# A change to a kernel

A Trainium2 kernel in raw Bass. Each change is traced through the code before it is run; then its result is given, and at the end why.

## The inputs

From the reference program:

~~~python
D_MODEL = 1024
BATCH = 1
SEQ = 256
DEPTH = 2
DEC_BATCH = 8
DEC_SEQ = 1
PAST_LEN = 2048
PAGE_SIZE = 128
N_META = 16
D_A = D_MODEL // 2
S5_GROUP = 16
S5_GROUPS = D_A // S5_GROUP
S5_STATE = 64
DT_MIN = 1e-3
DT_MAX = 1e-1
D_B = D_MODEL // 2
RW_HEAD = 64
RW_HEADS = D_B // RW_HEAD
LORA_W = 64
LORA_A = 64
LORA_G = 128
GN_EPS = 64e-5
P_RW = 3 * D_B + LORA_W + LORA_A + LORA_G
P_IN = D_A + P_RW + 2 * D_MODEL
D_FF = 2816
N_EXPERTS = 8
TOP_K = 2
D_EXPERT = 3584
N_DENSE = (DEPTH + 1) // 2
N_MOE = DEPTH // 2
RMS_EPS = 1e-6
kernel_name = 'hybrid_gated_s5_rwkv7_moe_step'
~~~

The reference program's inputs, by name, type and shape:

~~~text
x_prompt: float32 [1, 256, 1024]
x_sample: float32 [8, 1, 1024]
state_s5_re: float32 [2, 8, 32, 64]
state_s5_im: float32 [2, 8, 32, 64]
state_rwkv: float32 [2, 8, 8, 64, 64]
state_shift: float32 [2, 8, 1792]
meta_tokens: float32 [16, 1024]
norm_mix: float32 [2, 1024]
w_in: float32 [2, 1024, 4352]
s5_lam_re: float32 [2, 32, 64]
s5_lam_im: float32 [2, 32, 64]
s5_log_dt: float32 [2, 32]
s5_b_re: float32 [2, 32, 64, 16]
s5_b_im: float32 [2, 32, 64, 16]
s5_c_re: float32 [2, 32, 16, 64]
s5_c_im: float32 [2, 32, 16, 64]
s5_d: float32 [2, 512]
s5_glu1: float32 [2, 512, 1024]
s5_glu2: float32 [2, 512, 1024]
rw_mu: float32 [2, 1792]
rw_w0: float32 [2, 512]
rw_w_up: float32 [2, 64, 512]
rw_a0: float32 [2, 512]
rw_a_up: float32 [2, 64, 512]
rw_g_up: float32 [2, 128, 512]
rw_k_k: float32 [2, 512]
rw_k_a: float32 [2, 512]
rw_r_k: float32 [2, 8, 64]
rw_gn_g: float32 [2, 512]
rw_gn_b: float32 [2, 512]
rw_w_bo: float32 [2, 512, 1024]
w_out: float32 [2, 1024, 1024]
norm_ffn: float32 [2, 1024]
ffn_w1: float32 [1, 1024, 2816]
ffn_w3: float32 [1, 1024, 2816]
ffn_w2: float32 [1, 2816, 1024]
moe_router: float32 [1, 1024, 8]
moe_w1: float32 [1, 8, 1024, 3584]
moe_w3: float32 [1, 8, 1024, 3584]
moe_w2: float32 [1, 8, 3584, 1024]
norm_final: float32 [1024]
~~~

## The kernel

This version passes the check below. Parts that the changes do not touch are left out, as marked.

~~~python
import math
from contextlib import ExitStack
import numpy as np
import concourse.bass as bass
from concourse import mybir
ALU = mybir.AluOpType
ACT = mybir.ActivationFunctionType
AX = mybir.AxisListType
F32 = mybir.dt.float32
I32 = mybir.dt.int32
U32 = mybir.dt.uint32
F32R = mybir.dt.float32r
P = 128
DEPTH = 2
D = 1024
DC = D // P
N_META = 16
TP = 272
NS = 8
T = TP + NS
# ... lines 21 to 25 left out
NK = TP // L4
LEVELS = 8
XW = 1 + NK + NS
# ... lines 29 to 33 left out
PIN = DA + PRW + 2 * D
CIN = PIN // P
DFF = 2816
# ... lines 37 to 48 stand in the diff
FIRST_CHUNK = TP % CH
CHUNKS = [slice(FIRST_CHUNK + CH * c, FIRST_CHUNK + CH * (c + 1)) for c in range(TP // CH)]
NCH = len(CHUNKS)
# ... lines 52 to 67 left out
SLOT = 2048
RING = 7
WIN_TILES = [2] * 15 + [1] * 4
S_WIN, S_GLU, S_WBO, S_WOUT = len(WIN_TILES), 4, 2, 4
# ... lines 72 to 79 stand in the diff
PV = {}
_at = 0
for _n, _w in (("norm_mix", DC), ("norm_ffn", DC), ("d", CA), ("mu", CR), ("w0", CB), ("a0", CB),
# ... lines 83 to 87 left out
TWO_PI = 2 * math.pi
C1 = 6.28125
C2 = float(np.float32(TWO_PI - C1))
# ... lines 91 to 110 stand in the diff
        def sb(name, shape, dt=F32):
            return ctx.enter_context(nc.sbuf_tensor(name, shape, dt))
        def sem(name):
            return ctx.enter_context(nc.semaphore(name))
        arena = sb("arena", [P, 29472])
        arena_at = nc.sbuf_base - 4 * 29472
        def half(name, at, *shape):
            return nc.alloc_sbuf_tensor_at(name, [P, *shape], F32R, offset=arena_at + 4 * at).ap()
        ring = sb("ring", [P, RING, SLOT])
        ring_at = nc.sbuf_base - 4 * RING * SLOT
# ... lines 121 to 123 left out
        ident = sb("ident", [P, P])
        before = sb("before", [P, P])
# ... lines 126 to 147 left out
        token_i, row_i = sb("token_i", [P, 1], I32), sb("row_i", [P, NJ], I32)
        ids = sb("ids", [P, 10])
        pools = [ctx.enter_context(nc.psum_tensor(f"bank{i}", [P, 512], F32)) for i in range(8)]
        def ar(at, *shape):
            n = 1
            for s in shape:
                n *= s
            v = arena[:, at:at + n]
            if len(shape) == 1:
                return v
            names = "abcd"[:len(shape)]
            return v.rearrange(f"p ({' '.join(names)}) -> p {' '.join(names)}",
                               **{k: s for k, s in zip(names[1:], shape[1:])})
# ... lines 161 to 196 left out
        fw_hi = [half(f"fw_hi{i}", at, SLOT) for i, at in enumerate((23232, 25280, 27328, 0))]
        route = ar(14560, 12, 3, E)
        w_lo = [nc.alloc_sbuf_tensor_at(f"w_lo{i}", [P, SLOT], F32R, offset=ring_at + 4 * SLOT * i).ap() for i in range(RING)]
        he = ar(12288, DC, CAP)
        chosen, place = (ar(14336 + 30 * i, 3, E + 2) for i in range(2))
        table = ar(14400, 3, E + 2, 3)
        w_col, w_slot = ar(14496, 3, 3), ar(14508, NJ)
        row_f = ar(14512, NJ)
        h_tok, y_got = ar(14848, 3, D), ar(14848, 3, 2, D)
# ... lines 206 to 213 stand in the diff
                 "y5_done", "lora_ps", "lora_in", "lora_out", "exps", "z_ready", "kk_sq", "kk_ps", "kk_norm", "cum_ready",
                 "bonus_in", "bonus_ps", "bonus_out", "fm_ready", "glu_ps", "glu_value_ps", "glu_sig", "glu_out",
                 "tok_ps", "tok_out", "s_tok_ps", "s_tok_out",
# ... lines 217 to 223 left out
                 "count_out", "sel_ready", "rows_stored", "list_out", "row_scaled", "row_out", "got", "y_cleared", "y_row_out", "y_last_out", "y_row_stored", "y_loaded", "y_sum", "gt_ps", "he_out",
                 "st_ps", "st_out", "sel_ps", "sel_out", "eup_silu", "eup_act", "et_ps", "et_out", "em_ps",
# ... lines 226 to 234 stand in the diff
            return slot(MIX_AT[l] + S_WIN - HELD + 1 + i)
        def unit(u_, engine):
            return S[f"unit{u_}_{engine}"]
        def room(l, unit, i, n=1):
            k = ROOM * unit + i
            if unit < 2:
                at = held(l, k // 8)[:, k % 8 * 256:(k % 8 + n) * 256]
            else:
                k -= 2 * ROOM
                at = ar(4480 + 256 * k if k < 8 else 7840 + 256 * (k - 8), 256 * n)
            return at.rearrange("p (f t) -> p f t", f=CB * n)
        def tokens(l, m, j):
            k = 2 * ROOM + 2 * j
            if m:
                at = ar(13056 + 512 * j, 512)
            else:
                at = held(l, k // 8)[:, k % 8 * 256:(k % 8 + 2) * 256]
# ... lines 252 to 275 left out
        def _(sp):
            sp.dma_start(lam[:], a["lam"]).then_inc(S["lam_in"], 16)
            sp.dma_start(ones[:], a["ones"]).then_inc(S["ones_in"], 16)
            for i in range(2):
                q = slice(4 * i, 4 * i + 4)
                sp.dma_start(x[:, q], a["x"][:, q]).then_inc(S[f"x_in{i}"], 16)
            for t, n in FIRST:
                sp.dma_start(t[:], a[n]).then_inc(S["first_in"], 16)
            for s in range(RING):
                sp.dma_start(ring[:, s, :], a["wstream"][s]).then_inc(slot_in[s], 16)
# ... lines 286 to 305 stand in the diff
                sp.dma_start(a["y"][:, q], h[:, q, N_META:T]).then_inc(S["y_stored"], 16)
            sp.wait_ge(S["y_stored"], 64)
        @block.gpsimd
        def _(pool):
            def gather(i):
                pool.wait_ge(S["rows_stored"], 48)
                pool.wait_ge(S["list_out"], i + 1)
                pool.indirect_dma_start(h_got[0:CAP], None, a["tokens"], bass.IndirectOffsetOnAxis(token_i[0:CAP, 0:1].bitcast(U32), 0))\
                    .then_inc(S["got"], 16)
            def scatter(i):
                pool.wait_ge(S["y_cleared"], 16 * (i // E + 1))
                pool.wait_ge(S["y_row_out"], i + 1)
# ... lines 318 to 322 left out
            def one_pass(p):
# ... lines 324 to 330 left out
                pool.wait_ge(S["y_row_stored"], 16 * NJ * (i0 + E))
                for m, (t0, nt) in enumerate(M_TILES):
                    q = slice(CAP + 2 * (t0 - N_META), CAP + 2 * (t0 - N_META + nt))
                    pool.dma_start(y_got[0:nt, m], a["parts"][q].rearrange("(t j) d -> t j d", j=2)).then_inc(S["y_loaded"], 16)
            def next_pass(p):
                pool.wait_ge(S["y_loaded"], p * 48)
                pool.dma_start(a["parts"][CAP:Y_ROWS], a["zeros"]).then_inc(S["y_cleared"], 16)
                one_pass(p)
            for l in range(DEPTH):
# ... lines 340 to 346 left out
                if l == 0:
                    pool.dma_start(a["parts"][CAP:Y_ROWS], a["zeros"]).then_inc(S["y_cleared"], 16)
# ... lines 349 to 375 left out
        def _(pe):
            def mm(out, lhsT, rhs, start=True, stop=True, **k):
                return nc.tensor.matmul(out, lhsT, rhs, start=start, stop=stop, **k)
            def products(out, pairs, done, release=False):
                for i, (w, r) in enumerate(pairs):
                    ins = mm(out, w, r, i == 0, i == len(pairs) - 1)
                    if i == 0 and release:
                        ins.then_inc(S["weights_used"], 1)
                if done is not None:
                    ins.then_inc(S[done], 1)
            def give_back():
                pe.nop().then_inc(S["weights_used"], 1)
            def arrived(n):
                pe.wait_ge(slot_in[n % RING], 16 * (n // RING + 1))
            def norm(i):
                for c in range(DC):
                    pe.wait_ge(S["norm_sq"], DC * i + c + 1)
                    last = mm(pools[0][:, 0:wide(i >= 3)], ones[:], squares(i)[:, c, own(i >= 3)], c == 0, c == DC - 1)
                    if c == 0 and i in (1, 3):
                        last.then_inc(S["weights_used"], 1)
                last.then_inc(S["norm_ps"], 1)
            def proj_tile(l, n, at):
# ... lines 398 to 403 left out
                if n == 0:
                    for k in range(DC):
                        pe.wait_ge(S["h_ready"], 2 * l * DC + k + 1)
                        last = mm(pools[0][:, 0:T], w[:, j, k, :], h[:, k, :], k == 0, k == DC - 1)
                        if k == 0 and l:
                            last.then_inc(S["weights_used"], 1)
# ... lines 410 to 434 left out
            def inputs(l, half_):
# ... lines 436 to 440 left out
                for i in range(2):
                    aa = 2 * half_ + i
                    for c in range(2):
                        at = (2 * i + c) * (NK + NS)
# ... lines 445 to 453 left out
            def y5_tile(l, aa):
# ... lines 455 to 466 left out
                for i in range(L4):
                    lo, n = (i * NK, NK) if i < 3 else (3 * NK, NK + NS)
                    for c in range(2):
                        for b in range(4):
                            j = 4 * aa + b
                            src = xs[:, j, c, 0:NK] if i < 3 else xs[:, j, c, 1:XW]
# ... lines 473 to 475 left out
            def glu_half(l, n, c):
                s = MIX_AT[l] + S_WIN + n // 2
                bank = glu_bank(n, c)
# ... lines 479 to 543 left out
            def s_tokens(l, j):
                bank = 5
# ... lines 546 to 549 left out
                src = (z[:, 8:12, :], beta_e, chi_e)[j]
# ... lines 551 to 578 left out
            def s_state(l):
# ... lines 580 to 586 left out
                for f in range(CB):
                    for par in range(2):
                        last = mm(pools[7][half_(par), f * N:(f + 1) * N], s_tok[1][t, f, par, :], s_u[t, f, par, :],
                                  False, True, skip_group_check=True)
# ... lines 591 to 616 left out
            def token_rows(l, m, j):
                bank = ((5, 5, 5), (1, 3, 5))[m][j]
# ... lines 619 to 626 left out
                src = (z[:, 8:12, :], beta_e, chi_e)[j]
# ... lines 628 to 755 left out
            def samples_rows(l, i):
# ... lines 757 to 761 left out
                for j, row in enumerate((0, 32)):
                    for f in range(CB):
                        src = (sm[:, f, :, 0], z[:, 8 + f, TP:T], beta_e[:, f, TP:T], chi_e[:, f, TP:T])[2 * i + j]
# ... lines 765 to 873 left out
            def finish_rwkv(l):
                pe.wait_ge(S["o_out"], 2 * (l + 1))
                pe.wait_ge(S["so_out"], CB * (l + 1))
                pe.nop().then_inc(S["weights_used"], S_GLU + HELD - 1)
# ... lines 878 to 916 left out
            def mix(l):
                norm(2 * l)
                at, n = [], 0
# ... lines 920 to 946 left out
            def split_products(out, w, r, start, stop, release=False):
                (wh, wl), (rh, rl) = w, r
                first = mm(out, wh, rh, start, False)
                if release:
                    first.then_inc(S["weights_used"], 1)
# ... lines 952 to 986 left out
            def routing():
# ... lines 988 to 1003 left out
                for m, (t0, nt) in enumerate(M_TILES):
                    o = pools[2][0:nt, m * E:(m + 1) * E]
                    for mp in range(m):
                        mm(o, ones[:, 0:nt], chosen[:, mp, 1:E + 1], mp == 0, False)
                    mm(o, before[0:nt, 0:nt], chosen[0:nt, m, 1:E + 1], m == 0, True)
                for m, (t0, nt) in enumerate(M_TILES):
                    last = mm(pools[2][:, 3 * E:4 * E], ones[0:nt, :], chosen[0:nt, m, 1:E + 1], m == 0, m == 2)
                last.then_inc(S["count_ps"], 1)
            def turn_gathered(k):
                for half_ in range(2):
# ... lines 1014 to 1020 stand in the diff
                if n == 0:
                    pe.wait_ge(S["y_sum"], k * 3 + 3)
# ... lines 1023 to 1029 stand in the diff
                return slice(GT * k, GT * k + GT)
            def combine_last(k):
                pe.wait_ge(S["sel_out"], k * NJ + NJ)
                pe.wait_ge(S["y_last_out"], k + 1)
                pe.wait_ge(S["em_out"], k * 2 * DC + DC)
                for half_ in range(2):
                    for j in range(NJ):
                        for c in range(4):
                            last = mm(pools[LAST_BANKS[half_][c]][:, 0:TM], y_row[quarter(c), j, half_ * P:(half_ + 1) * P],
                                      sel_t[quarter(c), j, :], j == 0, j == NJ - 1)
# ... lines 1040 to 1046 stand in the diff
                    last.then_inc(S["sel_ps"], 1)
            def list_slots(i):
                pe.wait_ge(S["sel_ready"], i + 1)
# ... lines 1050 to 1112 stand in the diff
                with pe.Fori(0, E - 1) as e:
                    expert(e + i0)
                expert(i0 + (E - 1), p)
                combine_last(p)
            def experts():
# ... lines 1118 to 1121 left out
                with pe.If(npass > 1):
                    with pe.Fori(1, npass) as p:
# ... lines 1124 to 1135 left out
        def _(ac):
            def fn(out, in_, func, **k):
                return nc.scalar.activation(out, in_, func, **k)
            def ffn_rounded(n):
                k = FFN_AT + n
                ac.wait_ge(slot_in[k % RING], 16 * (k // RING + 1))
                fn(fw_hi[n % 4], slot(k), ACT.Identity).then_inc(S["ffn_hi"], 1)
            def norm(i):
# ... lines 1144 to 1158 left out
                fn(rstd[:, 0, own(i >= 3)], pools[0][:, 0:wide(i >= 3)], ACT.Sqrt, scale=1.0 / D, bias=eps[:, 0:1]).then_inc(S["norm_rt"], 1)
            def proj_out(l, n):
                ac.wait_ge(S["proj_ps"], CIN * l + n + 1)
                src = pools[n % 3][:, 0:T]
# ... lines 1163 to 1174 left out
            def inputs(l, half_):
                ac.wait_ge(S["f_ps"], 2 * l + half_ + 1)
                for b in range(4):
                    src = pools[4 + b][:, 0:4 * (NK + NS)].rearrange("p (a c k) -> p a c k", a=2, c=2)
                    fn(xs[:, 8 * half_ + b:8 * half_ + b + 5:4, :, 1:XW], src, ACT.Identity).then_inc(S["f_out"], 1)
            def mix(l):
# ... lines 1181 to 1202 left out
                for i in range(3):
                    for f in range(CB):
                        k = 4 * i + f
                        ac.wait_ge(S["lora_ps"], 3 * CB * l + k + 1)
                        src = pools[4 + k % 4][:, 0:T]
# ... lines 1208 to 1225 left out
                fn(kr[:, :, 1, :], cum, ACT.Exp, scale=-math.exp(-0.5)).then_inc(S["exps"], 1)
                ac.wait_ge(S["exps"], 3 * l + 1)
                fn(beta_e, chi_e, ACT.Exp, scale=-math.exp(-0.5)).then_inc(S["exps"], 1)
                fn(kr[:, :, 0, :], cum_x, ACT.Exp, scale=-math.exp(-0.5)).then_inc(S["exps"], 1)
# ... lines 1230 to 1239 left out
                fn(rstd[:, 0, own(l)], pools[4][:, 0:wide(l)], ACT.Sqrt, scale=1.0 / N, bias=eps[:, 1:2]).then_inc(S["o_std"], 1)
            def copied(done, of, n, out, in_):
                ac.wait_ge(of, n)
                fn(out, in_, ACT.Identity).then_inc(done, 1)
# ... lines 1244 to 1286 left out
            def outputs(l, m):
                ac.wait_ge(S["o_ps"], 2 * l + m + 1)
                for c in range(2):
                    fn(o_t[:, :, CHUNKS[2 * m + c]], quad(4 * m + 1 + 2 * c, 1), ACT.Identity).then_inc(S["o_act"], 1)
# ... lines 1291 to 1356 left out
            def ffn():
                norm(1)
                for g in range(DC // 2):
                    ac.wait_ge(S["h_ready"], DC + 2 * g + 2)
                    fn(h_hi[:, 2 * g:2 * g + 2], h_f[:, 2 * g:2 * g + 2], ACT.Identity).then_inc(S["h_hi_out"], 1)
                for n in range(AHEAD, S_FUP + S_FDOWN + AHEAD):
                    m = n - AHEAD
                    if m < CF:
                        ac.wait_ge(S["up_ps"], m + 1)
                        fn(silu_s[:, m % 2, :], pools[2 * (m % 2)][:, 0:T], ACT.Silu).then_inc(S["up_silu"], 1)
                    if n < S_FUP + S_FDOWN:
                        if n >= 4:
                            ac.wait_ge(S["weights_used"], FFN_AT + n - 3)
                        ffn_rounded(n)
                    if m < CF:
                        ac.wait_ge(S["act_ready"], m + 1)
                        fn(act_hi[:, m, :], act_f[:, m % 2, :], ACT.Identity).then_inc(S["act_hi_out"], 1)
            def routing():
                norm(3)
                for m, (t0, nt) in enumerate(M_TILES):
                    for half_ in range(2):
                        n = 2 * m + half_
                        ac.wait_ge(S["ht_ps"], n + 1)
                        fn(h_tok[0:nt, m, 512 * half_:512 * half_ + 512], pools[4 + n % 4][0:nt, :], ACT.Identity)\
                            .then_inc(S["ht_out"], 1)
                    ac.wait_ge(S["ht_out"], 2 * m + 2)
                    ac.dma_start(a["tokens"][t0 - N_META:t0 - N_META + nt], h_tok[0:nt, m]).then_inc(S["rows_stored"], 16)
                ac.wait_ge(S["gates_in"], 1)
                fn(route[:, 6, :, 0:2], route[:, 5, :, 0:2], ACT.Sigmoid).then_inc(S["gates_out"], 1)
            def used(i, n):
                ac.wait_ge(S["weights_used"], i * S_EXPERT + (S_DENSE + n))
# ... lines 1388 to 1427 stand in the diff
                    expert(e + i0)
                expert(i0 + (E - 1), p)
# ... lines 1430 to 1436 stand in the diff
                ac.wait_ge(S["n_ready"], 1)
                npass = ac.value_load(n_int[0:1, 0:1], min_val=1, max_val=3)
                with ac.If(npass > 1):
                    with ac.Fori(1, npass) as p:
# ... lines 1441 to 1454 left out
        def _(dve):
# ... lines 1456 to 1563 left out
            def scan(l):
# ... lines 1565 to 1578 left out
                for k, src, dst, n in levels:
# ... lines 1580 to 1582 left out
                    t0, t1 = (t[:, :, :, 0:n] for t in scan_t)
# ... lines 1584 to 1591 left out
                v.nop().then_inc(S["scan_done"], 1)
# ... lines 1593 to 1599 left out
            def mix(l):
# ... lines 1601 to 1696 left out
                v.nop().then_inc(S["x_ready"], 1)
# ... lines 1698 to 1911 left out
            def ffn():
# ... lines 1913 to 1915 left out
                at = PV["norm_ffn"][0]
# ... lines 1917 to 1948 left out
                v.nop().then_inc(S["x_ready"], 1)
            def routing():
# ... lines 1951 to 1954 left out
                v.tensor_copy(row_i[:], ids[:, 6:6 + NJ]).then_inc(S["row_out"], 1)
# ... lines 1956 to 1979 left out
                for m in range(3):
                    stt(out=table[:, m, 1:E + 1, 2], in0=route[:, 8, m], scalar=ids[:, 3 + m:4 + m], in1=table[:, m, 1:E + 1, 2],
                        op0=ALU.mult, op1=ALU.add)
                    ins = ts(table[:, m, 1:E + 1, 1], table[:, m, 1:E + 1, 1], ids[:, m:m + 1], None, ALU.mult)
# ... lines 1984 to 1991 left out
                dve.wait_ge(S["count_ps"], 1)
                for m, (t0, nt) in enumerate(M_TILES):
# ... lines 1994 to 2000 stand in the diff
                step(ts(route[:, 11, 0, 2:3], route[:, 11, 0, 0:1], 2 * CAP + 0.5, None, ALU.is_gt))
                step(tt(route[:, 11, 0, 1:2], route[:, 11, 0, 1:2], route[:, 11, 0, 2:3], ALU.add))
                v.tensor_copy(n_int[:], route[:, 11, 0, 1:2]).then_inc(S["n_ready"], 1)
            def select(e):
                for m, (t0, nt) in enumerate(M_TILES):
                    v.tensor_scalar(sel[0:nt, m, :], iota[0:nt, 0:CAP], place[0:nt, m, bass.ds(e, 1)],
                                    chosen[0:nt, m, bass.ds(e, 1)], ALU.is_equal, ALU.mult)
# ... lines 2008 to 2018 stand in the diff
                dve.wait_ge(S["y_loaded"], p * 48 + 48)
                for m, (t0, nt) in enumerate(M_TILES):
                    v.tensor_tensor(y_got[0:nt, m, 0], y_got[0:nt, m, 0], y_got[0:nt, m, 1], ALU.add).then_inc(S["y_sum"], 1)
            def combined(k, n, chunk, bank):
                dve.wait_ge(S["em_ps"], k * 2 * DC + (n + 1))
# ... lines 2024 to 2054 stand in the diff
                tokens_out(i0)
                if first:
                    count_passes()
                    dve.wait_ge(S["n_ready"], 1)
                    passes.append(dve.value_load(n_int[0:1, 0:1], min_val=1, max_val=3))
                with dve.Fori(0, E - 1) as e:
# ... lines 2061 to 2065 left out
            def experts():
                one_pass(0, 0, True)
                npass = passes[0]
                with dve.If(npass > 1):
                    with dve.Fori(1, npass) as p:
                        v.tensor_scalar(place, place, float(CAP), None, ALU.subtract).then_inc(S["place_moved"], 1)
                        dve.wait_ge(S["place_moved"], p)
                        one_pass(p, p * E)
                v.memset(w_slot, 0.0).then_inc(S["x_ready"], 1)
# ... lines 2075 to 2106 left out
def _slot(parts):
    out = np.zeros((P, SLOT), np.float32)
    at = 0
# ... lines 2110 to 2116 left out
def _stream(i):
    slots = []
    for l in range(DEPTH):
        n = 0
        cols = [*range(CA, CA + CR), *range(CA), *range(CA + CR, CIN)]
        for k in WIN_TILES:
            slots.append(_slot([_tile(i["w_in"][l], c) for c in cols[n:n + k]]))
            n += k
        for n in range(0, DC, 2):
            slots.append(_slot([_tile(i[w][l], n + j) for j in range(2) for w in ("s5_glu1", "s5_glu2")]))
        for n in range(0, DC, 4):
            slots.append(_slot([_tile(i["rw_w_bo"][l], n + j) for j in range(4)]))
        for n in range(0, DC, 2):
            slots.append(_slot([_tile(i["w_out"][l], n + j) for j in range(2)]))
        if l == 0:
            for n in range(CF):
                slots.append(_slot([_tile(i[w][0], n) for w in ("ffn_w1", "ffn_w3")]))
            blocks = [_tile(i["ffn_w2"][0], n)[:, k] for n in range(DC) for k in range(CF)]
            for b in range(0, len(blocks), 16):
# ... lines 2136 to 2152 stand in the diff
    a["pv"] = np.concatenate([_cols(i[names[k]].reshape(DEPTH, -1)) for k in PV], 2)
    a["nfin"] = _cols(i["norm_final"])
    def states(v):
        return _cols(v.reshape(DEPTH, G5 * S5P)).reshape(P, DEPTH * JT)
    a["lam"] = np.stack([states(i["s5_lam_re"]), states(i["s5_lam_im"]),
                         states(np.repeat(i["s5_log_dt"][:, :, None], S5P, 2))], 1)
    a["x0"] = np.stack([_cols(i[k].reshape(DEPTH, NS, -1)).transpose(0, 1, 3, 2) for k in ("state_s5_re", "state_s5_im")], 2)
    a["s0"] = i["state_rwkv"].reshape(DEPTH, NS, CB, 2, N, N).transpose(0, 3, 5, 2, 1, 4).reshape(DEPTH, P, CB, NS, N)
    a["shift0"] = _cols(i["state_shift"]).transpose(0, 1, 3, 2)
    a["router"] = i["moe_router"][0].reshape(DC, P, E).transpose(1, 0, 2)
# ... lines 2163 to 2184 left out
def kernel(**inputs):
# ... lines 2186 to 2193 left out
    a["parts"] = nc.dram_tensor("parts_dram", (Y_ROWS, D), F32, kind="Internal").ap()
# ... lines 2195 to 2197 left out
~~~

## The check

Each version is built for the chip and then run in the instruction-level simulator with its race detector on. The run must end, and the outputs must be finite and agree with the reference within bounds. A version can fail by a data race, a semaphore race, a deadlock, NaN or inf, wrong values, a read of memory that it has not written, or a refusal by the build. The simulator fills memory that was never written with NaN and refuses most reads of bytes that still belong to an earlier tile.

## Change 1, to the kernel above

~~~diff
--- before.py
+++ after.py
@@ -37,12 +37,15 @@
 CF = DFF // P
 E = 8
 DE = 3584
-FW = 512
-NG = DE // FW
 CAP = 96
 GT = 32
 NJ = CAP // GT
-WC = FW // 4
+NQ = P // GT
+SG = 2
+WC = DE // SG // NQ
+NB = DE // NQ // P
+SB = (3, 4)
+DQ = D // NQ
 TM = T - N_META
 M_TILES = [(N_META, 128), (N_META + 128, 128), (TP, NS)]
 CH = 64
@@ -72,8 +75,11 @@
 S_MIX = S_WIN + S_GLU + S_WBO + S_WOUT
 S_FUP, S_FDOWN = CF, DC * CF // 16
 S_DENSE = 2 * S_MIX + S_FUP + S_FDOWN
-S_EXPERT = 6 * NG
-assert S_DENSE % RING == 0 and S_EXPERT % RING == 0
+ESLOT = NQ * WC
+ERING = RING * SLOT // ESLOT
+S_UP, S_DOWN = 2 * SG * DC, DE * D // P // ESLOT
+S_EXPERT = S_UP + S_DOWN
+assert S_DENSE % RING == 0 and S_EXPERT % ERING == 0 and S_DOWN * ESLOT * P == DE * D
 MIX_AT = [0, S_MIX + S_FUP + S_FDOWN]
 FFN_AT = S_MIX
 AHEAD = 3
@@ -91,20 +97,18 @@
 C3 = TWO_PI - C1 - C2
 ROUND = 12582912.0
 PI_IN = 3.1415925
-def expert_slots():
-    order = []
-    for g in range(NG):
-        order += [("w1", g, 0), ("w1", g, 1), ("w3", g, 0), ("w3", g, 1)]
-        if g >= 2:
-            order += [("w2", g - 2, 0), ("w2", g - 2, 1)]
-    return order + [("w2", g, i) for g in (NG - 2, NG - 1) for i in range(2)]
-ORDER = expert_slots()
-SLOT_OF = {k: n for n, k in enumerate(ORDER)}
-assert len(ORDER) == S_EXPERT
-TURN = {SLOT_OF["w3", g, 1] + 2: g for g in range(NG)}
-TURN_SEL, LIST, TURN_GATHERED = 10, 14, SLOT_OF["w3", NG - 1, 1]
-COMBINE = {28 + i: (2 * i, 2 * i + 1) for i in range(4)}
-LAST_BANKS = ((0, 1, 6, 7), (2, 3, 4, 5))
+def up_slot(s, kind, q):
+    return (2 * s + kind) * DC + q
+def down_at(c, q):
+    b = NQ * c + q
+    n = ESLOT // DQ
+    return S_UP + b // n, b % n * DQ
+LIST = up_slot(0, 1, 4)
+TURN_0 = up_slot(1, 0, 2)
+TURN_1, TURN_SEL, TURN_GATHERED = 6, 8, 12
+COMBINE = {16 + i: (2 * i, 2 * i + 1) for i in range(4)}
+LISTED = DQ
+LAST_BANKS = ((3, 4, 5, 0), (1, 2, 6, 7))
 Y_ROWS = CAP + 2 * TM
 def build(nc, a, debug=None):
     with ExitStack() as ctx:
@@ -206,8 +210,8 @@
         sel, sel_t = ar(20992, 3, CAP), ar(21280, NJ, TM)
         h_got = ar(22080, D)
         y_row = ar(23104, NJ, D // 4)
-        act_e, sil_e = ar(23872, NJ * P), ar(24256, NJ * P)
-        at = ar(24640, 2, NJ, P)
+        act_e, sil_e = ar(0, NJ, SG * WC), ar(2688, NJ, WC)
+        at = ar(4032, NB, NJ, P)
         names = ["x_in0", "x_in1", "ones_in", "first_in", "consts", "small_w", "s0_in", "shift_out", "s5_copied", "s5_out", "rw_out", "y_stored",
                  "norm_sq", "norm_ps", "norm_rt", "h_ready", "x_ready", "disc_exp", "disc_ang",
                  "proj_ps", "proj_out", "place_moved", "lam_in", "bpow_out", "cpow_out", "bl_ps", "bl_out", "g_ps", "g_out", "f_ps", "f_out", "scan_done", "y5_ps", "y5_mix",
@@ -226,9 +230,14 @@
                  "em_out", "weights_used", "dve_step", "n_ready"]
         S = {n: sem(n) for n in names}
         slot_in = [sem(f"slot_in{i}") for i in range(RING)]
+        eslot_in = slot_in + [sem(f"eslot_in{i}") for i in range(RING, ERING)]
+        eslot_from = [16 * S_DENSE // RING] * RING + [0] * (ERING - RING)
         block = ctx.enter_context(nc.Block())
         def slot(n):
             return ring[:, n % RING, :]
+        rooms = ring.rearrange("p r n -> p (r n)")
+        def eslot(n):
+            return rooms[:, n % ERING * ESLOT:n % ERING * ESLOT + ESLOT]
         def squares(i):
             return sq_2 if i == 2 else sq
         def held(l, i):
@@ -286,20 +295,28 @@
                 if s == 1:
                     for t, n in CONSTS:
                         sp.dma_start(t[:], a[n]).then_inc(S["consts"], 16)
-            with sp.Fori(1, (S_DENSE + E * S_EXPERT) // RING) as r:
+            with sp.Fori(1, S_DENSE // RING) as r:
                 for s in range(RING):
                     sp.wait_ge(S["weights_used"], r * RING + (s - RING + 1))
                     sp.dma_start(ring[:, s, :], a["wstream"][bass.ds(r * RING + s, 1)].rearrange("o p n -> (o p) n"))\
                         .then_inc(slot_in[s], 16)
+            for s in range(ERING):
+                sp.wait_ge(S["weights_used"], S_DENSE - RING + ((s + 1) * ESLOT - 1) // SLOT + 1)
+                sp.dma_start(eslot(s), a["estream"][s]).then_inc(eslot_in[s], 16)
+            with sp.Fori(1, E * S_EXPERT // ERING) as r:
+                for s in range(ERING):
+                    sp.wait_ge(S["weights_used"], r * ERING + (S_DENSE + s - ERING + 1))
+                    sp.dma_start(eslot(s), a["estream"][bass.ds(r * ERING + s, 1)].rearrange("o p n -> (o p) n"))\
+                        .then_inc(eslot_in[s], 16)
             sp.wait_ge(S["n_ready"], 1)
             npass = sp.value_load(n_int[0:1, 0:1], min_val=1, max_val=3)
             with sp.If(npass > 1):
                 with sp.Fori(1, npass) as p:
-                    with sp.Fori(0, E * S_EXPERT // RING) as r:
-                        for s in range(RING):
-                            sp.wait_ge(S["weights_used"], p * (E * S_EXPERT) + r * RING + (S_DENSE + s - RING + 1))
-                            sp.dma_start(ring[:, s, :], a["wstream"][bass.ds(r * RING + (S_DENSE + s), 1)]
-                                         .rearrange("o p n -> (o p) n")).then_inc(slot_in[s], 16)
+                    with sp.Fori(0, E * S_EXPERT // ERING) as r:
+                        for s in range(ERING):
+                            sp.wait_ge(S["weights_used"], p * (E * S_EXPERT) + r * ERING + (S_DENSE + s - ERING + 1))
+                            sp.dma_start(eslot(s), a["estream"][bass.ds(r * ERING + s, 1)].rearrange("o p n -> (o p) n"))\
+                                .then_inc(eslot_in[s], 16)
             for i in range(4):
                 q = slice(2 * i, 2 * i + 2)
                 sp.wait_ge(S["h_ready"], 4 * DC + 2 * i + 2)
@@ -1014,7 +1031,7 @@
                     pe.wait_ge(S["got"], k * 16 + 16)
                     for j in range(4):
                         n = 4 * half_ + j
-                        last = nc.tensor.transpose(pools[6 + half_][:, j * CAP:(j + 1) * CAP], h_got[0:CAP, n * P:(n + 1) * P],
+                        last = nc.tensor.transpose(pools[3 + half_][:, j * CAP:(j + 1) * CAP], h_got[0:CAP, n * P:(n + 1) * P],
                                                    ident[0:CAP, 0:CAP])
                     last.then_inc(S["gt_ps"], 1)
             def combine_parts(k, n):
@@ -1023,7 +1040,7 @@
                 if n >= 2:
                     pe.wait_ge(S["em_out"], k * 2 * DC + (n - 1))
                 for m, (t0, nt) in enumerate(M_TILES):
-                    last = nc.tensor.transpose(pools[6 + n % 2][:, t0 - N_META:t0 - N_META + nt], y_got[0:nt, m, 0, n * P:(n + 1) * P],
+                    last = nc.tensor.transpose(pools[3 + n % 2][:, t0 - N_META:t0 - N_META + nt], y_got[0:nt, m, 0, n * P:(n + 1) * P],
                                                ident[0:nt, 0:nt])
                 last.then_inc(S["em_ps"], 1)
             def quarter(k):
@@ -1040,7 +1057,7 @@
                             if j == NJ - 1:
                                 last.then_inc(S["em_ps"], 1)
             def turn_sel(k):
-                for j, bank in enumerate((6, 7, 3)):
+                for j, bank in enumerate((3, 4, 5)):
                     for m, (t0, nt) in enumerate(M_TILES):
                         for c in range(4):
                             last = mm(pools[bank][quarter(c), t0 - N_META:t0 - N_META + nt], sel[0:nt, m, quarter(j)], ident[0:nt, 0:nt])
@@ -1050,63 +1067,77 @@
                 if not isinstance(i, int) or i:
                     pe.wait_ge(S["row_out"], i + 1)
                     pe.wait_ge(S["st_out"], i)
+                    pe.wait_ge(S["y_row_out"], i)
                 for m, (t0, nt) in enumerate(M_TILES):
                     for j in range(NJ + 1):
                         for c in range(4 if j < NJ else NJ):
-                            last = mm(pools[3][quarter(c), 320 + 4 * j:323 + 4 * j], sel[0:nt, m, quarter(j if j < NJ else c)], w_col[0:nt, m, :],
+                            last = mm(pools[7][quarter(c), LISTED + 4 * j:LISTED + 4 * j + 3], sel[0:nt, m, quarter(j if j < NJ else c)], w_col[0:nt, m, :],
                                       m == 0 and j == 0, m == 2, skip_group_check=True)
                 last.then_inc(S["st_ps"], 1)
+            def expert_arrived(i, n):
+                pe.wait_ge(eslot_in[n % ERING], (i * (S_EXPERT // ERING) + (n // ERING + 1)) * 16 + eslot_from[n % ERING])
+            def up_products(i, s, kind, q):
+                n = up_slot(s, kind, q)
+                expert_arrived(i, n)
+                w = eslot(n).rearrange("p (k m) -> p k m", k=NQ)
+                for j in range(NJ):
+                    for k in range(NQ):
+                        last = mm(pools[NJ * kind + j][quarter(k), 0:WC], he[:, q, quarter(j)], w[:, k, :], q == 0, q == DC - 1)
+                last.then_inc(S["weights_used"], 1)
+            def turn_act(i, s):
+                pe.wait_ge(S["eup_act"], i * (SG * NJ) + (s + 1) * NJ)
+                b0 = SB[0] * s
+                for j in range(NJ):
+                    for b in range(SB[s]):
+                        last = nc.tensor.transpose(pools[NJ * (1 - s) + j][:, b * P:(b + 1) * P], act_e[:, j, (b0 + b) * P:(b0 + b + 1) * P],
+                                                   ident[:])
+                    last.then_inc(S["et_ps"], 1)
+            def down_products(i, c):
+                b, part = c // NQ, c % NQ
+                if c == 0:
+                    pe.wait_ge(S["y_row_out"], i + 1)
+                if c == NQ * SB[0]:
+                    pe.wait_ge(S["et_out"], i * (SG * NJ) + SG * NJ)
+                for q in (0, NQ - 1):
+                    if down_at(c, q)[1] == 0 or q and down_at(c, q)[1] < q * DQ:
+                        expert_arrived(i, down_at(c, q)[0])
+                for t in range(NJ):
+                    for q in range(NQ):
+                        n, at_ = down_at(c, q)
+                        last = mm(pools[6 + t // 2][quarter(q), t % 2 * DQ:t % 2 * DQ + DQ], at[:, b, t, quarter(part)],
+                                  eslot(n)[:, at_:at_ + DQ], c == 0 and t != 1, c == NB * NQ - 1, skip_group_check=True)
+                if any(down_at(c, q)[1] + DQ == ESLOT for q in range(NQ)):
+                    last.then_inc(S["weights_used"], 1)
             def expert(i, last_of=None):
-                for n, (kind, g, part) in enumerate(ORDER):
-                    pe.wait_ge(slot_in[n % RING], (i * (S_EXPERT // RING) + (S_DENSE // RING + n // RING + 1)) * 16)
-                    if n == 0:
-                        pe.wait_ge(S["he_out"], i * 2 + 2)
-                    if kind == "w1" and part == 0:
-                        pe.wait_ge(S["eup_silu"], i * NG + (g + 1))
-                    if kind == "w3" and part == 0:
-                        pe.wait_ge(S["eup_act"], i * NG + (g + 1))
-                    if kind != "w2":
-                        w = slot(n).rearrange("p (k m) -> p k m", k=4)
-                        for c in range(4):
-                            q = 4 * part + c
-                            for j in range(NJ):
-                                for k in range(4):
-                                    last = mm(pools[0 if kind == "w1" else 1][quarter(k), j * WC:(j + 1) * WC], he[:, q, quarter(j)],
-                                              w[:, c, k * WC:(k + 1) * WC], q == 0 and j == 0, q == DC - 1, skip_group_check=True)
-                    else:
-                        if part == 0:
-                            pe.wait_ge(S["et_out"], i * NG + (g + 1))
-                            if g == 0:
-                                pe.wait_ge(S["y_row_out"], i + 1)
-                        w = slot(n).rearrange("p (j m) -> p j m", j=2)
-                        for j in range(2):
-                            b = 2 * part + j
-                            for t in range(NJ):
-                                for k in range(4):
-                                    last = mm(pools[4 + t // 2][quarter(k), t % 2 * 256:t % 2 * 256 + 256], at[:, g % 2, t, quarter(b)],
-                                              w[:, j, k * 256:(k + 1) * 256], g == 0 and b == 0 and t != 1, g == NG - 1 and b == 3,
-                                              skip_group_check=True)
-                    last.then_inc(S["weights_used"], 1)
-                    if n in TURN:
-                        gt = TURN[n]
-                        pe.wait_ge(S["eup_act"], i * NG + (gt + 2))
-                        if gt:
-                            pe.wait_ge(S["et_out"], i * NG + gt)
-                        for t in range(NJ):
-                            last = nc.tensor.transpose(pools[2][:, t * P:(t + 1) * P], act_e[:, t * P:(t + 1) * P], ident[:])
-                        last.then_inc(S["et_ps"], 1)
+                pe.wait_ge(S["he_out"], i * 2 + 2)
+                for s in range(SG):
+                    for kind in range(2):
+                        if s:
+                            if kind == 0:
+                                pe.wait_ge(S["eup_silu"], i * (SG * NJ) + NJ)
+                            else:
+                                pe.wait_ge(S["et_out"], i * (SG * NJ) + NJ)
+                        for q in range(DC):
+                            up_products(i, s, kind, q)
+                            n = up_slot(s, kind, q)
+                            if n == LIST and last_of is None:
+                                list_slots(i + 1)
+                            if n == TURN_0:
+                                turn_act(i, 0)
+                for c in range(NB * NQ):
+                    down_products(i, c)
+                    if c == TURN_1:
+                        turn_act(i, 1)
                     if last_of is None:
-                        if n == LIST:
-                            list_slots(i + 1)
-                        if n == TURN_GATHERED:
+                        if c == TURN_GATHERED:
                             turn_gathered(i + 1)
                     else:
-                        if n == TURN_SEL:
+                        if c == TURN_SEL:
                             turn_sel(last_of)
-                        for c in COMBINE.get(n, ()):
-                            if n == 28:
-                                pe.wait_ge(S["sel_out"], last_of * NJ + NJ)
-                            combine_parts(last_of, c)
+                        if c == min(COMBINE):
+                            pe.wait_ge(S["sel_out"], last_of * NJ + NJ)
+                        for n in COMBINE.get(c, ()):
+                            combine_parts(last_of, n)
             def one_pass(p, i0):
                 list_slots(i0)
                 turn_gathered(i0)
@@ -1388,40 +1419,42 @@
             def gather_turned(k):
                 for half_ in range(2):
                     ac.wait_ge(S["gt_ps"], k * 2 + (half_ + 1))
-                    fn(he[:, 4 * half_:4 * half_ + 4, :], pools[6 + half_][:, 0:4 * CAP].rearrange("p (c s) -> p c s", c=4),
+                    fn(he[:, 4 * half_:4 * half_ + 4, :], pools[3 + half_][:, 0:4 * CAP].rearrange("p (c s) -> p c s", c=4),
                        ACT.Identity).then_inc(S["he_out"], 1)
             def row_out(i, done):
                 used(i, 0)
                 for j in range(NJ):
-                    ins = fn(y_row[:, j], pools[4 + j // 2][:, j % 2 * 256:j % 2 * 256 + 256], ACT.Identity, scale=w_slot[:, j:j + 1])
+                    ins = fn(y_row[:, j], pools[6 + j // 2][:, j % 2 * DQ:j % 2 * DQ + DQ], ACT.Identity, scale=w_slot[:, j:j + 1])
                 ins.then_inc(S[done], 1)
             def weight_out(i):
                 ac.wait_ge(S["st_ps"], i + 1)
                 ac.wait_ge(S["y_row_out"], i + 1)
-                fn(w_slot[:, :], pools[3][:, 320:320 + 4 * NJ:4], ACT.Identity).then_inc(S["st_out"], 1)
+                fn(w_slot[:, :], pools[7][:, LISTED:LISTED + 4 * NJ:4], ACT.Identity).then_inc(S["st_out"], 1)
             def sel_out(k):
-                for j, bank in enumerate((6, 7, 3)):
+                for j, bank in enumerate((3, 4, 5)):
                     ac.wait_ge(S["sel_ps"], k * NJ + (j + 1))
                     fn(sel_t[:, j], pools[bank][:, 0:TM], ACT.Identity).then_inc(S["sel_out"], 1)
-            def silu_out(i, g):
-                used(i, SLOT_OF["w1", g, 1] + 1)
-                ac.wait_ge(S["eup_act"], i * NG + (g + 1))
-                fn(sil_e, pools[0][:, 0:NJ * WC], ACT.Silu).then_inc(S["eup_silu"], 1)
-            def turned_out(i, g):
-                ac.wait_ge(S["et_ps"], i * NG + (g + 1))
-                fn(at[:, g % 2], pools[2][:, 0:NJ * P].rearrange("p (t b) -> p t b", t=NJ), ACT.Identity).then_inc(S["et_out"], 1)
+            def silu_out(i, s):
+                used(i, up_slot(s, 0, DC - 1) + 1)
+                ac.wait_ge(S["eup_act"], i * (SG * NJ) + s * NJ)
+                for j in range(NJ):
+                    fn(sil_e[:, j], pools[j][:, 0:WC], ACT.Silu).then_inc(S["eup_silu"], 1)
+            def turned_out(i, s):
+                for j in range(NJ):
+                    ac.wait_ge(S["et_ps"], i * (SG * NJ) + (s * NJ + j + 1))
+                    src = pools[NJ * (1 - s) + j][:, 0:SB[s] * P].rearrange("p (b t) -> p b t", b=SB[s])
+                    fn(at[:, SB[0] * s:SB[0] * s + SB[s], j], src, ACT.Identity).then_inc(S["et_out"], 1)
             def expert(i, last_of=None):
                 row_out(i, "y_row_out")
                 weight_out(i)
                 silu_out(i, 0)
-                for g in range(1, NG):
-                    silu_out(i, g)
-                    turned_out(i, g - 1)
-                    if g == 3 and last_of is not None:
-                        sel_out(last_of)
+                turned_out(i, 0)
+                silu_out(i, 1)
+                turned_out(i, 1)
                 if last_of is None:
                     gather_turned(i + 1)
-                turned_out(i, NG - 1)
+                else:
+                    sel_out(last_of)
             def one_pass(p, i0):
                 gather_turned(i0)
                 with ac.Fori(0, E - 1) as e:
@@ -1430,7 +1463,6 @@
                 ac.wait_ge(S["st_out"], i0 + E)
                 row_out(i0 + E, "y_last_out")
             def experts():
-                nc.scalar.nop().then_inc(S["eup_silu"], 1)
                 ac.wait_ge(S["count_out"], 1)
                 ac.wait_ge(S["rows_stored"], 48)
                 one_pass(0, 0)
@@ -1994,7 +2026,6 @@
                     v.tensor_copy(place[0:nt, m, 1:E + 1], pools[2][0:nt, m * E:(m + 1) * E])
                 step(v.tensor_reduce(route[:, 11, 0, 0:1], pools[2][:, 3 * E:4 * E], AX.X, ALU.max))
                 v.nop().then_inc(S["count_out"], 1)
-                v.nop().then_inc(S["eup_act"], 1)
             def count_passes():
                 tt, ts = v.tensor_tensor, v.tensor_scalar
                 step(ts(route[:, 11, 0, 1:2], route[:, 11, 0, 0:1], CAP + 0.5, 1.0, ALU.is_gt, ALU.add))
@@ -2008,11 +2039,11 @@
                 v.tensor_copy(w_col, table[:, :, bass.ds(e, 1), :].rearrange("p m o j -> p m (o j)")).then_inc(S["sel_ready"], 1)
             def tokens_out(i):
                 dve.wait_ge(S["st_ps"], i + 1)
-                v.tensor_copy(token_i[0:CAP], pools[3][0:CAP, 321 + 4 * NJ:322 + 4 * NJ]).then_inc(S["list_out"], 1)
+                v.tensor_copy(token_i[0:CAP], pools[7][0:CAP, LISTED + 4 * NJ + 1:LISTED + 4 * NJ + 2]).then_inc(S["list_out"], 1)
             def rows_out(i):
                 dve.wait_ge(S["st_ps"], i + 1)
                 dve.wait_ge(S["y_row_stored"], i * 16 * NJ + 16 * NJ)
-                v.tensor_scalar(row_f, pools[3][:, 322:322 + 4 * NJ:4], 4.0, ids[:, 9:10], ALU.mult, ALU.add).then_inc(S["row_scaled"], 1)
+                v.tensor_scalar(row_f, pools[7][:, LISTED + 2:LISTED + 2 + 4 * NJ:4], 4.0, ids[:, 9:10], ALU.mult, ALU.add).then_inc(S["row_scaled"], 1)
                 dve.wait_ge(S["row_scaled"], i + 1)
                 v.tensor_tensor(row_i[:], row_f, ids[:, 6:6 + NJ], ALU.max).then_inc(S["row_out"], 1)
             def parts_sum(p):
@@ -2024,31 +2055,23 @@
                 v.tensor_tensor(x[:, chunk, N_META:T], x[:, chunk, N_META:T], pools[bank][:, 0:TM], ALU.add).then_inc(S["em_out"], 1)
             def combine_out(k, slot_):
                 for n in COMBINE[slot_]:
-                    combined(k, n, n, 6 + n % 2)
-            def act_out(i, g):
-                dve.wait_ge(S["eup_silu"], i * NG + (g + 2))
-                dve.wait_ge(S["weights_used"], i * S_EXPERT + (S_DENSE + SLOT_OF["w3", g, 1] + 1))
-                v.tensor_tensor(act_e, sil_e, pools[1][:, 0:NJ * WC], ALU.mult).then_inc(S["eup_act"], 1)
+                    combined(k, n, n, 3 + n % 2)
+            def act_out(i, s):
+                dve.wait_ge(S["weights_used"], i * S_EXPERT + (S_DENSE + up_slot(s, 1, DC - 1) + 1))
+                for j in range(NJ):
+                    dve.wait_ge(S["eup_silu"], i * (SG * NJ) + (s * NJ + j + 1))
+                    v.tensor_tensor(act_e[:, j, s * WC:(s + 1) * WC], sil_e[:, j], pools[NJ + j][:, 0:WC], ALU.mult).then_inc(S["eup_act"], 1)
             def expert(e, i, last_of=None):
-                act_out(i, 0)
                 rows_out(i)
                 if last_of is None:
                     select(e + 2)
+                    tokens_out(i + 1)
+                act_out(i, 0)
                 act_out(i, 1)
-                act_out(i, 2)
-                if last_of is None:
-                    tokens_out(i + 1)
-                act_out(i, 3)
-                act_out(i, 4)
-                if last_of is None:
-                    act_out(i, 5)
-                else:
+                if last_of is not None:
                     parts_sum(last_of)
-                    combine_out(last_of, 28)
-                    act_out(i, 5)
-                    for n in (29, 30, 31):
+                    for n in COMBINE:
                         combine_out(last_of, n)
-                act_out(i, 6)
             def one_pass(p, i0, first=False):
                 v.memset(w_slot, 0.0)
                 select(1)
@@ -2136,17 +2159,23 @@
                 slots.append(_slot(blocks[b:b + 16]))
     slots = np.stack(slots)
     assert slots.shape[0] == S_DENSE
-    up = [i[w][0].reshape(E, 2, 4, P, NG, FW).transpose(0, 4, 1, 3, 2, 5).reshape(E, NG, 2, P, SLOT) for w in ("moe_w1", "moe_w3")]
-    down = i["moe_w2"][0].reshape(E, NG, 2, 2, P, D).transpose(0, 1, 2, 4, 3, 5).reshape(E, NG, 2, P, SLOT)
-    experts = np.empty((E, S_EXPERT, P, SLOT), np.float32)
-    parts = {"w1": up[0], "w3": up[1], "w2": down}
-    for n, (kind, g, part) in enumerate(ORDER):
-        experts[:, n] = parts[kind][:, g, part]
-    return np.concatenate([slots, experts.reshape(E * S_EXPERT, P, SLOT)])
+    return slots
+def _experts(i):
+    up = [i[w][0].reshape(E, DC, P, SG, NQ, WC).transpose(0, 3, 1, 2, 4, 5).reshape(E, SG, DC, P, ESLOT) for w in ("moe_w1", "moe_w3")]
+    at = np.arange(NB * P)
+    feature = at // WC * (NQ * WC) + at % WC + WC * np.arange(NQ)[:, None]
+    rows = feature.reshape(NQ, NB, P).transpose(1, 0, 2).reshape(NB * NQ, P)
+    down = i["moe_w2"][0][:, rows].reshape(E, NB * NQ, P, NQ, DQ).transpose(0, 1, 3, 2, 4).reshape(E, S_DOWN, ESLOT // DQ, P, DQ)
+    out = np.empty((E, S_EXPERT, P, ESLOT), np.float32)
+    for s in range(SG):
+        for kind in range(2):
+            out[:, up_slot(s, kind, 0):up_slot(s, kind, DC - 1) + 1] = up[kind][:, s]
+    out[:, S_UP:] = down.transpose(0, 1, 3, 2, 4).reshape(E, S_DOWN, P, ESLOT)
+    return out.reshape(E * S_EXPERT, P, ESLOT)
 def layout(inputs):
     i = {k: np.asarray(v) for k, v in inputs.items()}
     a = _constants()
-    a["wstream"] = _stream(i)
+    a["wstream"], a["estream"] = _stream(i), _experts(i)
     a["x"] = _cols(np.concatenate([i["meta_tokens"], i["x_prompt"][0], i["x_sample"][:, 0]])).transpose(0, 2, 1)
     names = {"norm_mix": "norm_mix", "norm_ffn": "norm_ffn", "d": "s5_d", "mu": "rw_mu", "w0": "rw_w0", "a0": "rw_a0",
              "k_k": "rw_k_k", "k_a": "rw_k_a", "r_k": "rw_r_k", "gn_g": "rw_gn_g", "gn_b": "rw_gn_b"}
~~~

### Trace

1. The diff in order.
   - Constants: WC=3584/2/4=448, NB=7, SB=(3,4), DQ=256, LISTED=256.
   - Streams: ESLOT=1792, ERING=14336//1792=8, S_UP=32, S_DOWN=16, S_EXPERT=48.
   - SBUF views: `act_e` at arena 0..2688, `sil_e` 2688..4032, `at` 4032..6720.
   - Semaphores: `eslot_in` reuses the seven of `slot_in` and adds one; `eslot_from` offsets them.
   - sync: the dense loop ends at S_DENSE; new `estream` loops follow.
   - PE: gather and parts transposes move to banks 3 and 4, sel to 3 to 5, lists to bank 7, up to banks 0 to 5, down to banks 6 and 7.
   - ACT and DVE: reads follow the new banks, per-j silu and act; two seeding nops are removed.
   - Host: `_experts` lays out weights.

2. Stream arithmetic. S_MIX=29 and S_DENSE=58+22+11=91, so 91%7=0 and 48%8=0. `Fori(1, 13)` loads dense slots 7 to 90. Does the first expert load overwrite a live dense slot? The wait is 84+((s+1)*1792-1)//2048+1: s=0 gives 85, s=1 gives 86, s=6 and s=7 give 91. Each covers the last 2048-word slot that the range touches. Later, r=1, s=0 waits 92, the release of expert slot 0; p=1, r=0, s=0 waits 384+84=468, the release of expert slot 376, which lies in position 0. Closed by these counts.

3. Semaphore values. Dense loads leave each `slot_in` at 13*16=208, which is `16 * S_DENSE // RING`. `expert_arrived` for i=0, n=0 waits 224; for i=1, n=47 it waits (6+6)*16+208=400. Can two DMAs be in flight on one semaphore? Load s waits at least until dense slot 84+s was consumed, hence arrived. The eighth starts at 0. No ambiguous wait appears.

4. Down slots. b=4c+q runs 0..111, 7 blocks a slot, slots 32..47. The arrival test at q=3 fires for (4c+3)%7 in 0,1,2, and at q=0 for 4c%7=0, so every new slot is awaited in the c that enters it. For c=1, b=4..7: offset of q=3 is 0, awaited. Releases come when b%7=6, 16 times: c=1 (b=6), c=3 (b=13), ..., c=27 (b=111). Total 32+16=48, agreeing with `used(i, 0)`.

5. Host layout. Up feature = s*1792+k*448+m, and `feature` gives the same for column a=s*448+m. Rows become (b, quarter), which is c=4b+part. The PE reads `at[:, b, t, quarter(part)]` and columns q*256, the order of `reshape(E, NB * NQ, P, NQ, DQ).transpose(0, 1, 3, 2, 4)`. Block 3 spans columns 384..511 across both halves, and is turned only with s=1. Values agree.

6. PE banks 0 to 2. s=0 kind 0 overwrites what `turned_out(i-1, 1)` read; ACT does that before `gather_turned`, and PE waits `he_out` 2i+2. s=1 kind 0 waits `eup_silu` 6i+3. `turn_act(i, 1)` at c=6 waits `eup_act` 6i+6, which requires silu 6i+6. Widths 448 and 4*128=512 fit one bank. The removed nops seeded old offsets; the new first wait is `eup_act` >= 0, so nothing lacks a seed.

7. Banks 3 to 5. `turn_act(i, 0)` at slot 18 waits `eup_act` 6i+3, after DVE's reads. s=1 kind 1 waits `et_out` 6i+3. `turn_gathered` at c=12 and `turn_sel` at c=8 follow the `eup_act` 6i+6 wait at c=6. `combine_parts` follows `sel_out`, and from n=2 waits `em_out`. `combine_last` waits `sel_out`, `y_last_out` and `em_out`. Every reuse has a wait.

8. Bank 7 now holds list columns 256..271 beside down columns 0..255. Does a list start wipe an open down sum? `list_slots(i+1)` at slot 12 precedes down(i), and `pe.wait_ge(S["y_row_out"], i)` with that argument means row_out(i) has read down(i-1). In reverse, down's start at c=0, t=2 clears the list's bits; per the Trainium skill's PSUM page only bits are cleared, the data stays. List m sums are complete by then. Data survives for `weight_out(i+1)`.

9. Does down(i) write bank 7 while DVE's `tokens_out(i+1)` reads it? DVE runs `tokens_out(i + 1)` before `act_out(i, 0)`, and PE passed `eup_act` 6i+3 before down; the PSUM page calls the VectorE queue strict FIFO. `rows_out(i)` is covered by `row_out` i+2 (one seed from routing), `weight_out(i)` by `st_out` i+1. In pass 2, `list_slots(8)` meets DVE's last combined read of bank 7, but `sel_ready` comes from a later DVE select. Closed.

10. First use of banks 6 and 7. `row_out(0)` multiplies them by zero; NaN would survive that. Routing's `ht` copies read banks 4+n%4 full width for n=2 and n=3 with nt=128, so banks 6 and 7 were written. ACT's read of bank 7 precedes `gates_out` on ACT, and the table that select copies holds gates; the exact DVE wait is among left-out lines. List columns alter only 256 and up.

11. Deadlock. DVE at `tokens_out(i+1)` needs list_slots at slot 12, which needs `sel_ready`, `row_out`, `st_out` and `y_row_out`. Those come from DVE's earlier steps, ACT's `row_out` and `weight_out`, and Pool's scatter, none needing slot 16. `act_out(i, 0)` needs slot 15 released, and PE blocks only at 18. ACT's `turned_out(i, 0)` precedes `silu_out(i, 1)`; PE's kind 1 wait needs only the former. For the last expert `parts_sum` needs scatter 7, fed by `row_out(7)` at the expert's start. No cycle.

12. SBUF reuse. `act_e` is rewritten after weights_used 91+48(i+1)+16, past turn_act(i,1). `sil_e` waits `eup_act`; `at` follows PE order through `et_ps`. Arena 0..6720 was scratch of the earlier phases (`fw_hi3` at 0, `room` at 4480). Whether a layer-1 state store still reads it unawaited lies in left-out lines.

13. Operands. fp32 matmuls of 32x448 into quadrant tiles have starts at partitions 0, 32, 64, 96. Each up group owns its bank and quadrant, so starts at q=0 are separate and need no group skip. `ring.rearrange` flattens contiguous bytes. No new allocation of SBUF arises beyond the aliases.

14. Forecast. No printed step yields a fault. The riskiest new access is the shared bank 7, closed by `pe.wait_ge(S["y_row_out"], i)` together with the `eup_act` wait that follows `tokens_out`. Residual risk is the hidden occupancy of arena 0..6720. The version is expected to pass.

Verdict before the run: it passes the check (chance of passing: 77 in 100).

### Result

The version failed with a data race.

~~~text
PsumBankConflict: PSUM bank conflict (core 0): DVE READ(bank7) and the earlier Activation READ(bank7) both use PSUM bank 7, partitions 0-31, and nothing orders them: the earlier instruction is Activation instruction #430 and engine DVE is only synchronized with Activation instructions through #429.
Prior Instruction I-11926 : ACT Activation wait:S[y_row_out]>=R[Activation_tmp_11922] out=[dt.float32@arena_set+14508:[[29472, 128], [1, 3]]] in=[dt.float32@bank7_set+256:[[512, 128], [4, 3]], 0, 1, 0] func=ActivationFunctionType.Identity  update:S[st_out]++1
Current Instruction I-13892 : DVE TensorScalarPtr wait:S[y_row_stored]>=R[DVE_tmp_13889] out=[dt.float32@arena_set+14512:[[29472, 128], [1, 3]]] in=[dt.float32@bank7_set+258:[[512, 128], [4, 3]], 4, dt.float32@ids_set+9:[[10, 128], [1, 1]]] op0=AluOpType.mult reverse0=False op1=AluOpType.add reverse1=False apply_transpose=False is_tensor_scalar_addr=False is_scalar_tensor_tensor=False is_tensor_tensor_scan=False negate_second_output=False  update:S[row_scaled]++1
~~~

## Trying a fix

The message names two reads of bank 7, partitions 0-31. Activation #430 is `weight_out(i)`, columns 256 step 4, updating `st_out`; the DVE instruction is the `row_f` step of `rows_out(i)`, columns 258 step 4. DVE has waited for `st_ps` and `y_row_stored`. The latter follows the scatter, which follows `y_row_out`, raised by `row_out(i)` just before `weight_out(i)`: hence Activation only through #429. Before, DVE ran `act_out(i, 0)` first, whose `eup_silu` wait came after `weight_out(i)` on ACT. The change put `rows_out(i)` at the head of `expert` and so lost that order. The repair can order DVE behind `weight_out(i)`. Waiting in `rows_out` for `st_out` i+1 does that and keeps the new sequence. `tokens_out(i + 1)` is covered: `list_slots(i + 1)` itself waits for that count.

~~~diff
--- before.py
+++ after.py
@@ -2044,4 +2044,5 @@
                 dve.wait_ge(S["st_ps"], i + 1)
                 dve.wait_ge(S["y_row_stored"], i * 16 * NJ + 16 * NJ)
+                dve.wait_ge(S["st_out"], i + 1)
                 v.tensor_scalar(row_f, pools[7][:, LISTED + 2:LISTED + 2 + 4 * NJ:4], 4.0, ids[:, 9:10], ALU.mult, ALU.add).then_inc(S["row_scaled"], 1)
                 dve.wait_ge(S["row_scaled"], i + 1)
~~~

`st_out` rises once per expert, so i+1 is exactly the completion of `weight_out(i)`. That step needs only `st_ps` and `y_row_out`, not this expert's `rows_out`, so no cycle arises. The next ACT read of bank 7, `row_out(i + 1)`, follows down products that wait for DVE's `eup_act`. No memory is added. What remains is a second fault that the race hid: the reused arena 0..6720, or list data kept beside down sums. Chance of passing: 79 in 100.

The patched version passed the check.

The run confirms that this one wait orders the two reads and that no second fault lay behind it for the check; the patched version was not run on a chip. The patch cures the fault: in `rows_out(i)` DVE reads the list only once ACT's read has completed. It gives up only the overlap of those two reads, which the rule forbids, and keeps the new banks and the early `rows_out(i)`. That nothing earlier still uses arena 0..6720 rests on left-out lines and on this run alone.

## Why change 1 failed

The deciding rule, in the message and on the Trainium skill's PSUM page, is that two engines on one bank and quadrant need an order, reads included. The kernel before the change had the same pair on bank 3, protected by the `eup_silu` wait in `act_out(i, 0)`. On a chip the scatter's latency probably separates the reads; nothing guarantees it, and the timing was not run.

The trace in hindsight. Step 9 went wrong: "`rows_out(i)` is covered by `row_out` i+2 ... `weight_out(i)` by `st_out` i+1". Those waits order each reader against PE's next list. The two readers were never compared with each other, as if reads could not conflict.

The DVE `expert` hunk showed it: `rows_out(i)` now precedes `act_out(i, 0)`, and step 1 left that move out. Step 14 then named bank 7 the riskiest place and closed it with waits that do not concern this pair.

Step 3 also miscounts: for i=1, n=47 the position is 7, where `eslot_from` is 0, so the wait is 192, not 400. The code is right there. Step 11 says that PE blocks only at slot 18; it also waits for `eup_silu` before slot 16, as step 6 notes, but slot 15 has been released by then, so no cycle follows. Step 4's waits and its 16 releases hold.

To carry over. When a change moves a PSUM access ahead of a wait on the same engine, list every other engine that touches that bank in the same 32-partition quadrants, readers included, and name the wait that ordered each pair before and the one that does so now.
